# A change to a kernel

A Trainium2 kernel in Tile for eight cores. Each change is traced through the code before it is run; then its result is given, and at the end why.

## The inputs

From the reference program:

~~~python
D_MODEL = 1024
BATCH = 1
SEQ = 256
DEPTH = 2
N_Q_HEADS = 8
N_KV_HEADS = 2
HEAD_DIM = 128
Q_GROUP = N_Q_HEADS // N_KV_HEADS
ATTN_WIDTH = N_Q_HEADS * HEAD_DIM
KV_WIDTH = N_KV_HEADS * HEAD_DIM
ROPE_AXIS_DIM = HEAD_DIM // 2
ROPE_THETA = 10000.0
GRID_W = 64
Q_BLOCK = 128
LRU_WIDTH = D_MODEL
LRU_BLOCKS = 8
LRU_BLOCK_W = LRU_WIDTH // LRU_BLOCKS
CONV_WIDTH = 4
CONV_PAD_LEFT = 2
CONV_PAD_RIGHT = 1
LRU_C = 8.0
N_BRANCHES = 2
IN_WIDTH = ATTN_WIDTH + 2 * KV_WIDTH + 2 * LRU_WIDTH + N_BRANCHES * D_MODEL
D_FF = 2816
N_EXPERTS = 8
TOP_K = 2
EXPERT_FF = 3584
N_DENSE = (DEPTH + 1) // 2
N_MOE = DEPTH // 2
N_MOD = 6
NORM_EPS = 1e-6
kernel_name = "hybrid_rglru_gqa_axialrope_moe_encoder"
~~~

The reference program's inputs, by name, type and shape, before any split over the cores:

~~~text
x: bfloat16 [1, 256, 1024]
c: bfloat16 [1, 1024]
w_mod: bfloat16 [2, 1024, 6144]
b_mod: bfloat16 [2, 6144]
w_in: bfloat16 [2, 1024, 5632]
q_norm_gain: bfloat16 [2, 128]
k_norm_gain: bfloat16 [2, 128]
conv_w: bfloat16 [2, 4, 1024]
conv_b: bfloat16 [2, 1024]
lru_w_a: bfloat16 [2, 2, 8, 128, 128]
lru_b_a: bfloat16 [2, 2, 1024]
lru_w_x: bfloat16 [2, 2, 8, 128, 128]
lru_b_x: bfloat16 [2, 2, 1024]
lru_lambda: bfloat16 [2, 2, 1024]
w_o_attn: bfloat16 [2, 1024, 1024]
w_o_lru: bfloat16 [2, 1024, 1024]
w_out: bfloat16 [2, 1024, 1024]
ffn_w_gate: bfloat16 [1, 1024, 2816]
ffn_w_up: bfloat16 [1, 1024, 2816]
ffn_w_down: bfloat16 [1, 2816, 1024]
router_w: bfloat16 [1, 1024, 8]
router_b: bfloat16 [1, 8]
moe_w_gate: bfloat16 [1, 8, 1024, 3584]
moe_w_up: bfloat16 [1, 8, 1024, 3584]
moe_w_down: bfloat16 [1, 8, 3584, 1024]
final_gain: bfloat16 [1024]
~~~

## The kernel

This version passes the check below. Parts that the changes do not touch are left out, as marked.

~~~python
import math
from contextlib import ExitStack, contextmanager
import numpy as np
import ml_dtypes
import concourse.tile as tile
import concourse.bass as bass
from concourse import mybir
ALL = ("core_a", "core_b", "hbm")
BF = mybir.dt.bfloat16
F32 = mybir.dt.float32
ACT = mybir.ActivationFunctionType
OP = mybir.AluOpType
GROUPS = [list(range(8))]
EPS = 1e-6
P = 128
S = 256
def input_shard_spec():
    return {
        "w_mod": (None, None, ALL),
        "conv_w": (None, None, ALL),
        "conv_b": (None, ALL),
        "lru_w_a": (None, None, ALL, None, None),
# ... lines 23 to 36 left out
def _consts():
# ... lines 38 to 45 left out
    ident = np.eye(128)
# ... lines 47 to 51 left out
    before = np.triu(np.ones((128, 128)), 1)
    rowc = np.arange(256) + 1
    cb = np.concatenate([ident, ones, sel.reshape(128, 64), before, np.tile(rowc, (128, 1))], axis=1).astype(ml_dtypes.bfloat16)
# ... lines 55 to 59 left out
    cf = np.concatenate([ident, np.tile(iota8, (128, 1)), np.full((128, 2), -0.5), blk,
                         np.tile(pick_t, (128, 1)), np.tile(pick_w, (128, 1))], axis=1).astype(np.float32)
    cs = np.concatenate([cos, sin], axis=1).astype(np.float32)
    return cb, cf, cs
def kernel(tc, ins, outs):
    nc = tc.nc
    out = outs[0]
    V, A, G, T, SY = nc.vector, nc.scalar, nc.gpsimd, nc.tensor, nc.sync
# ... lines 68 to 72 left out
    with ExitStack() as es:
# ... lines 74 to 78 left out
        def ps(shape, dt=F32):
            tag = "ps"
            if turn[1]:
                turn[0] += 1
                tag = ("ps", "psb")[turn[0] % 2]
            return ppool[0].tile(shape, dt, name="ps", tag=tag)
        def warm(a, n):
            jp = ppool[0].tile([P, 256], F32, name="warm", tag="warm", bufs=1)
            for _ in range(n):
                T.matmul(jp[:], ident, a, start=True, stop=True)
        bulk = []
        LAG = 4
        def load(o, i, paced=True, after=None):
            d = SY.dma_start(out=o, in_=i)
            if after is not None:
                tc.add_manual_dep(d.ins, after.ins.name,
                                  mybir.DependencyInfo(mybir.DependencyClass.Sync, mybir.DependencyReason.DATA), reason="pace")
            if paced and len(bulk) >= LAG:
                tc.add_manual_dep(d.ins, bulk[-LAG].ins.name,
                                  mybir.DependencyInfo(mybir.DependencyClass.Sync, mybir.DependencyReason.DATA), reason="pace")
            bulk.append(d)
        pend = []
        def later(o, i):
            pend.append((o, i))
        def feed(n, after):
            for j in range(min(n, len(pend))):
                load(*pend.pop(0), after=after if j == 0 else None)
        open_ = []
        @contextmanager
        def exchange(outs):
            with tc.collective(replica_groups=GROUPS, shared_outs=outs, sems=len(outs)) as cc:
                open_.append((cc, iter(cc.sems)))
                yield
                open_.pop()
        def send(dst, src, **pattern):
            cc, it = open_[-1]
            sem = next(it)
            inc = cc.remote_dma_broadcast_einops(dst, src, remote_sem=sem, **pattern)
            cc.wait_inc(sem, inc, acquire=[dst])
        def all_gather(dst, src):
            send(dst, src, repeat="R p f -> S p R f")
        cb = pa.tile([P, 704], BF, name="cb")
        cf = pa.tile([P, 330], F32, name="cf")
        ident, ones = cb[:, 0:128], cb[:, 128:256]
        sel = cb[:, 256:320].rearrange("p (t m) -> p t m", t=2)
        before, iotaS = cb[:, 320:448], cb[:, 448:704]
        identf, iota8, blk = cf[:, 0:128], cf[:, 128:136], cf[:, 138:266]
        mh_t = pa.tile([P, 2], F32, name="mhalf")
        G.memset(mh_t[:], -0.5)
        mhalf = mh_t[:]
        onesf = pa.tile([P, P], F32, name="onesf")
        G.memset(onesf[:], 1.0)
        modT = [pa.tile([P, 8, 6], F32, name=f"modT{l}") for l in range(2)]
        x3k = pa.tile([P, 8, S], BF, name="x3k")
        rwhl = pa.tile([P, 2, 8, 8], BF, name="rwhl")
        lcst = pa.tile([P, 8], F32, name="lcst")
        sc2p = pa.tile([P, 8], F32, name="sc2p")
        giota = pa.tile([P, 4], F32, name="giota")
        Wg, Wu, Wd = {}, {}, {}
        def moe_tile(pool, e, w):
            d, n = ((Wg, "Wg"), (Wu, "Wu"), (Wd, "Wd"))[w]
            d[e] = pool.tile([P, 7, 1024] if w == 2 else [P, 8, 896], BF, name=f"{n}{e}")
        def moe_load(e, w):
            t = (Wg, Wu, Wd)[w][e]
            src = ins[("moe_w_gate", "moe_w_up", "moe_w_down")[w]][0, e]
            for a in range(0, 8 if w < 2 else 7):
                later(t[:, a], src[a * 128:(a + 1) * 128])
# ... lines 146 to 154 left out
        def tmp(shape, dt, name, bufs=1):
            name = share.get(name, name)
            return pw.tile(shape, dt, name=name, tag=name, bufs=bufs)
        rb = {0: pw.tile([8, P], BF, name="rowc"), 8: pw.tile([96, P], BF, name="rowb")}
        rows2 = pw.tile([P, P], BF, name="rows2")
        xtok = pw.tile([P, 2, 1024], BF, name="sq", tag="sq")
        wmod = [pmod.tile([P, 8, 768], BF, name=f"wmod{l}") for l in range(2)]
        SY.dma_start(out=rb[0][:], in_=ins["c"].rearrange("o (k p) -> (o k) p", p=P))
        A.dma_start(out=cb[:], in_=cbd[:, :])
        SY.dma_start(out=xtok[:], in_=ins["x"][0].rearrange("(t p) f -> p t f", p=P))
        A.dma_start(out=rb[8][:], in_=ins["b_mod"].rearrange("l (k p) -> (l k) p", p=P))
# ... lines 166 to 175 left out
        def load_win(l, w, js):
            for j in js:
                for a in (0, 4):
                    (load if l == 0 else later)(w[:, a:a + 4, j, :], ins["w_in"][l, a * 128:(a + 4) * 128, bass.ds(offs[j], 128)].rearrange("(k p) f -> p k f", p=P))
        def load_wo(l, w):
            for i, n in enumerate(["w_o_attn", "w_o_lru", "w_out"]):
                for a in (0, 4):
                    (load if l == 0 else later)(w[:, i, a:a + 4], ins[n][l, a * 128:(a + 4) * 128].rearrange("(k p) f -> p k f", p=P))
        lruw = []
        def load_lru(l):
            w = pw.tile([P, 4, 128], BF, name=f"lruw{l}")
            (load if l == 0 else later)(w[:, 0:2, :], ins["lru_w_a"][l, :, 0].rearrange("d i j -> i d j"))
            (load if l == 0 else later)(w[:, 2:4, :], ins["lru_w_x"][l, :, 0].rearrange("d i j -> i d j"))
            lruw.append(w)
        win0 = pl0.tile([P, 8, 7, 128], BF, name="win0")
        wo0 = pl0.tile([P, 3, 8, 128], BF, name="wo0")
        wfg = pl0.tile([P, 8, 352], BF, name="wfg")
        wfu = pl0.tile([P, 8, 352], BF, name="wfu")
        wfd = pl0.tile([P, 3, 1024], BF, name="wfd")
        cs = pw.tile([P, 512], F32, name="thr", tag="thr")
        cosR, sinR = cs[:, 0:256], cs[:, 256:512]
        grow = pw.tile([P, 2, 2, 128], BF, name="grow")
        rwt = pw.tile([P, 8, 8], BF, name="rwt")
        rbt = pw.tile([P, 8], BF, name="rbt")
# ... lines 200 to 220 left out
        vecs = pw.tile([P, 104], F32, name="vecs")
        def vec_rows(a, b):
            pr = ps([P, 104], BF)
            T.transpose(pr[:, 0:b - a], rb[a][:], ident[0:b - a, 0:b - a])
            return V.tensor_copy(out=vecs[:, a:b], in_=pr[:, 0:b - a])
        vec_rows(0, 8)
        cth = pw.tile([P, 8], F32, name="cth")
        A.activation(out=cth[:], in_=vecs[:, 0:8], func=ACT.Tanh, scale=0.5)
        cact2 = pw.tile([P, 8], F32, name="cact2")
        V.scalar_tensor_tensor(out=cact2[:], in0=cth[:], scalar=1.0, in1=vecs[:, 0:8], op0=OP.add, op1=OP.mult)
        cact = pw.tile([P, 8, 2], BF, name="cact")
        V.tensor_scalar(out=cact[:, :, 0], in0=cact2[:], scalar1=0.5, scalar2=None, op0=OP.mult)
# ... lines 233 to 241 left out
        ss0 = pw.tile([P, 2], F32, name="ss0")
        jnk = pw.tile([P, 2, 1024], BF, name="hT", tag="hT")
        A.activation(out=jnk[:, 0], in_=xtok[:, 0], func=ACT.Square, accum_out=ss0[:, 0:1])
        with tc.issue_after(cact_last.ins):
            x_sq = V.scalar_tensor_tensor(out=jnk[:, 1], in0=xtok[:, 1], scalar=1.0, in1=xtok[:, 1], op0=OP.mult, op1=OP.mult, accum_out=ss0[:, 1:2])
        V.tensor_scalar(out=ss0[:], in0=ss0[:], scalar1=1.0 / 1024, scalar2=EPS, op0=OP.mult, op1=OP.add)
        rs0 = pw.tile([P, 2], F32, name="rs0")
# ... lines 249 to 251 left out
        vec2 = pw.tile([P, 22], F32, name="vec2")
# ... lines 253 to 255 left out
        sp_a = pw.tile([P, 4], F32, name="sp_a")
        V.scalar_tensor_tensor(out=sp_a[:], in0=lam, scalar=-1.0, in1=lam, op0=OP.mult, op1=OP.min)
        sp_e = pw.tile([P, 4], F32, name="sp_e")
        A.activation(out=sp_e[:], in_=sp_a[:], func=ACT.Exp)
        sp_l = pw.tile([P, 4], F32, name="sp_l")
        A.activation(out=sp_l[:], in_=sp_e[:], func=ACT.Ln, bias=1.0)
        sp_m = pw.tile([P, 4], F32, name="sp_m")
        V.tensor_scalar(out=sp_m[:], in0=lam, scalar1=-1.0, scalar2=0.0, op0=OP.mult, op1=OP.max)
        hb = pw.tile([P, 8], F32, name="hb")
        V.tensor_scalar(out=hb[:], in0=vec2[:, 10:18], scalar1=0.5, scalar2=None, op0=OP.mult)
        dg0 = pw.tile([P, 2, 128], F32, name="nm_d", tag="nm_d")
# ... lines 267 to 270 left out
        rsb0 = pw.tile([P, S], F32, name="nm_rsb", tag="nm_rsb")
        A.activation(out=rsb0[:], in_=prw[:], func=ACT.Copy)
# ... lines 273 to 275 left out
        def do_mod(l):
            mine = pw.tile([P, 6], F32, name=f"modmine{l}")
            half = pw.tile([P, 6], F32, name=f"modhalf{l}")
# ... lines 279 to 290 left out
            s_ = pw.tile([P, 2, 8], F32, name=f"sc_{l}")
# ... lines 292 to 294 left out
            b_ = pw.tile([P, 2, 8], BF, name=f"shb_{l}")
# ... lines 296 to 298 left out
            go = pw.tile([P, 6], F32, name=f"gown{l}")
            V.tensor_copy(out=go[:], in_=mf.rearrange("p (t k) -> p t k", k=8)[:, :, bass.ds(pid, 1)].rearrange("p t o -> p (t o)"))
            gh = pw.tile([P, 2], F32, name=f"gh{l}")
# ... lines 302 to 304 left out
        raws = [pw.tile([P, 8, 6], F32, name=f"modraw{l}") for l in range(2)]
# ... lines 306 to 308 left out
        xnT = pw.tile([P, 8, S], F32, name="agol", tag="agol")
        h0 = pw.tile([P, 8, S], BF, name="hT", tag="hT")
# ... lines 311 to 317 left out
        xown = [pw.tile([P, S], F32, name=f"xown{i}") for i in range(2)]
        diag = pw.tile([P, 2, 4, 128], BF, name="diag")
        gcos = pw.tile([P, 2, 2, 2, 128], F32, name="gcos")
        gsin = pw.tile([P, 2, 2, 2, 128], F32, name="gsin")
        def diags(l):
            for j in range(4):
                (V, G)[l].tensor_scalar(out=diag[:, l, j], in0=ident, scalar1=vec2[:, 4 * l + j:4 * l + j + 1], scalar2=None, op0=OP.mult)
        def tables(l):
            for t in range(2):
                for i in range(2):
                    gr = grow[:, i, l, :]
                    (V, G)[l].tensor_tensor(out=gcos[:, l, t, i], in0=cosR[:, t * 128:(t + 1) * 128], in1=gr, op=OP.mult)
                    (V, G)[l].tensor_tensor(out=gsin[:, l, t, i].rearrange("p (a h f) -> p a h f", a=2, h=2),
                                    in0=sinR[:, t * 128:(t + 1) * 128].rearrange("p (a h f) -> p a h f", a=2, h=2),
                                    in1=gr.rearrange("p (a h f) -> p a h f", a=2, h=2)[:, :, ::-1, :], op=OP.mult)
        cur = [0]
        class Fold:
            def __init__(f, x, l, which):
                f.x, f.sc = x, lambda k: sc[l][:, which, k:k + 1]
                f.h = pw.tile([P, 8, S], BF, name="hT", tag="hT")
                f.sq = pw.tile([P, 8, S], BF, name="sq", tag="sq")
                for kk in range(3):
                    A.activation(out=f.sq[:, 2 * kk:2 * kk + 2], in_=x[:, 2 * kk:2 * kk + 2, :], func=ACT.Square)
                for k in range(8):
                    V.tensor_scalar(out=f.h[:, k], in0=x[:, k, :], scalar1=f.sc(k), scalar2=None, op0=OP.mult)
                    if k == 3:
                        V.tensor_tensor(out=f.sq[:, 6:8], in0=x[:, 6:8, :], in1=x[:, 6:8, :], op=OP.mult)
            def low(f):
                f.lo = pw.tile([P, 8, S], BF, name="hlo", tag="hlo")
                for k in range(8):
                    V.scalar_tensor_tensor(out=f.lo[:, k], in0=f.x[:, k, :], scalar=f.sc(k), in1=f.h[:, k], op0=OP.mult, op1=OP.subtract)
# ... lines 349 to 364 left out
            def rows(f):
                prow = ps([P, S])
                T.matmul(prow[:], onesf[:], f.dg[:].rearrange("p t f -> p (t f)"), start=True, stop=True)
                f.rsb = tmp([P, S], F32, "nm_rsb")
                A.activation(out=f.rsb[:], in_=prow[:], func=ACT.Copy)
                pin = ps([1, S])
                for t in range(2):
                    T.matmul(pin[:, t * 128:(t + 1) * 128], f.inv[:, t:t + 1], identf, start=True, stop=True)
                f.irow = tmp([1, S], BF, "nm_ir")
                A.activation(out=f.irow[:], in_=pin[:], func=ACT.Copy)
        def bias_row(l, which, w, n, name):
            r = pw.tile([1, n], BF, name=name)
            for a in range(0, n, 448):
                b = min(n, a + 448)
                p_ = ps([1, 448])
                for k in range(8):
                    T.matmul(p_[:, 0:b - a], shbf[l][:, which, k:k + 1], w(k)[:, a:b], start=(k == 0), stop=(k == 7))
                V.tensor_copy(out=r[:, a:b], in_=p_[:, 0:b - a])
            return r
        up = [None]
        def update(psum, g, nx):
            src, dst = xown[cur[0]], xown[1 - cur[0]]
            xb = tmp([P, S], BF, "xb")
            up[0] = V.scalar_tensor_tensor(out=xb[:], in0=psum[:], scalar=g, in1=src[:], op0=OP.mult, op1=OP.add)
            V.scalar_tensor_tensor(out=dst[:], in0=psum[:], scalar=g, in1=src[:], op0=OP.mult, op1=OP.add)
            cur[0] = 1 - cur[0]
            all_gather(nx[:], xb[:])
            if nx is x3k:
                gate_row()
            else:
                warm(xb[:], 14)
            return nx
        def gate_row():
            dgg = pw.tile([P, 8, 128], F32, name="hlo", tag="hlo")
            for k in range(8):
                G.tensor_scalar(out=dgg[:, k], in0=identf, scalar1=m1f[:, 40 + k:41 + k], scalar2=None, op0=OP.mult)
            for i in range(2):
                pgr = ps([P, 512])
                T.matmul(pgr[:], onesf[:], dgg[:, 4 * i:4 * i + 4].rearrange("p k f -> p (k f)"), start=True, stop=True)
                A.activation(out=g2row[:, i * 512:(i + 1) * 512], in_=pgr[:], func=ACT.Copy)
        def mixer(l, f, h, hlo, win, wo, brow, middle=None):
            agol = pw.tile([P, 2, 8, S], BF, name="agol", tag="agol")
            ag_m = pw.tile([P, 8, S], BF, name="sq", tag="sq")
            nx = x3k if l == 1 else pw.tile([P, 8, S], BF, name="xT", tag="xT", bufs=2)
            outs_ = [agol[:, 0], agol[:, 1], ag_m[:], nx[:]]
            if l == 0:
                outs_.insert(2, raws[1][:])
            with exchange(outs_):
                return mixer_(l, f, h, hlo, win, wo, brow, middle, agol, ag_m, nx)
        def mixer_(l, f, h, hlo, win, wo, brow, middle, agol, ag_m, nx):
            def proj(i, close=True):
                p_ = ps([P, S])
                for k in range(8):
                    T.matmul(p_[:], win[:, k, i, :], h[:, k, :], start=(k == 0), stop=(f is None and k == 7))
                if close:
                    bias(p_, i)
                return p_
            def bias(p_, i):
                if f is not None:
                    T.matmul(p_[:], brow[:, i * 128:(i + 1) * 128], f.irow[:], start=False, stop=True)
# ... lines 425 to 554 left out
            for o_ in last_tanh + [ex]:
                tc.add_manual_dep(sq_.ins, o_.ins.name, mybir.DependencyInfo(mybir.DependencyClass.NoSync, mybir.DependencyReason.DATA), reason="table order")
# ... lines 557 to 583 left out
            for k in range(8):
                T.matmul(pm[:], wo[:, 2, k, :], ag_m[:, k, :], start=(k == 0), stop=(k == 7))
            return update(pm, gown[l][:, 0:1], nx)
        def middle0():
            do_mod(1)
            with tc.issue_after(h_last.ins):
                xot = pw.tile([P, 2, 128], BF, name="xot")
                V.tensor_copy(out=giota[:], in_=iota8[:, bass.ds((pid // 4) * 4, 4)])
                V.tensor_copy(out=xot[:], in_=xtok[:, :, bass.ds(pid * 128, 128)])
                pto = ps([P, S], BF)
                for t in range(2):
                    T.transpose(pto[:, t * 128:(t + 1) * 128], xot[:, t], ident)
                V.tensor_copy(out=xown[0][:], in_=pto[:])
        h0lo = pw.tile([P, 8, S], BF, name="hlo", tag="hlo")
        with tc.issue_after(h_last.ins):
            nsh = pw.tile([P, 8], F32, name="nsh")
# ... lines 600 to 604 left out
        with tc.issue_after(lo_.ins):
            c4 = pw.tile([P, 4], F32, name="c4")
            c4n = pw.tile([P, 4], F32, name="c4n")
# ... lines 608 to 610 left out
            c2 = pw.tile([P, 4], F32, name="c2")
            c2b = pw.tile([P, 4], F32, name="c2b")
# ... lines 613 to 615 left out
            tables(0)
        with tc.issue_after(h_last.ins):
            tables(1)
            diags(1)
# ... lines 620 to 625 left out
        win1 = pb.tile([P, 8, 7, 128], BF, name="win1")
        wo1 = pb.tile([P, 3, 8, 128], BF, name="wo1")
# ... lines 628 to 633 left out
        V.tensor_scalar(out=sc2p[:], in0=m1f[:, 32:40], scalar1=1.0, scalar2=None, op0=OP.add)
        rwf = pw.tile([P, 8, 8], F32, name="rwf")
        V.tensor_tensor(out=rwf[:], in0=rwt[:], in1=sc2p[:].rearrange("p (k o) -> p k o", o=1).broadcast_to([P, 8, 8]), op=OP.mult)
        V.tensor_copy(out=rwhl[:, 0], in_=rwf[:])
        V.tensor_tensor(out=rwhl[:, 1], in0=rwf[:], in1=rwhl[:, 0], op=OP.subtract)
        V.tensor_tensor(out=rwf[:], in0=rwt[:], in1=m1f[:, 24:32].rearrange("p (k o) -> p k o", o=1).broadcast_to([P, 8, 8]), op=OP.mult)
        rss = pw.tile([P, 8], F32, name="rss")
        V.reduce_sum(out=rss[:], in_=rwf[:].rearrange("p k e -> p e k"), axis=mybir.AxisListType.X)
        plc = ps([P, 8])
        T.matmul(plc[:], onesf[:], rss[:], start=True, stop=True)
        V.tensor_tensor(out=lcst[:], in0=plc[:], in1=rbt[:], op=OP.add)
        f = Fold(x1, 0, 1)
        rcv = pw.tile([P, 8, S], BF, name="hlo", tag="hlo")
        x2 = pw.tile([P, 8, S], BF, name="xT", tag="xT", bufs=2)
        ffx = exchange([rcv[:], x2[:]])
        ffx.__enter__()
        hid = pw.tile([P, 3, S], BF, name="fhid")
        gu = []
        def ffn_in(j, br=False):
            w_ = 128 if j < 2 else 96
            for p_, wt, b_ in zip(gu[j], (wfg, wfu), (bfg, bfu)):
                if br:
                    T.matmul(p_[0:w_, :], b_[:, j * 128:j * 128 + w_], f.irow[:], start=False, stop=True)
                else:
                    for k in range(8):
                        T.matmul(p_[0:w_, :], wt[:, k, j * 128:j * 128 + w_], f.h[:, k, :], start=(k == 0), stop=False)
        for j in range(2):
            gu.append([ps([P, S]), ps([P, S])])
            ffn_in(j)
            if j == 0:
                f.stats()
        f.rows()
        for j in range(3):
            w_ = 128 if j < 2 else 96
            if j == 2:
                gu.append([ps([P, S]), ps([P, S])])
                ffn_in(2)
            ffn_in(j, True)
            pg, pu = gu[j]
            g_ = tmp([P, S], F32, "t1_q", 2)
            V.tensor_tensor(out=g_[0:w_], in0=pg[0:w_], in1=f.rsb[0:w_], op=OP.mult)
            th = tmp([P, S], F32, f"gt{j % 2}")
            A.activation(out=th[0:w_], in_=g_[0:w_], func=ACT.Tanh, scale=0.5)
            u_ = tmp([P, S], F32, "t2_q", 2)
            V.tensor_tensor(out=u_[0:w_], in0=pu[0:w_], in1=f.rsb[0:w_], op=OP.mult)
            V.tensor_tensor(out=u_[0:w_], in0=u_[0:w_], in1=g_[0:w_], op=OP.mult)
            V.scalar_tensor_tensor(out=hid[0:w_, j, :], in0=th[0:w_], scalar=1.0, in1=u_[0:w_], op0=OP.add, op1=OP.mult)
        part = pw.tile([P, 8, S], BF, name="hT", tag="hT")
        for o in range(4):
            pd = ps([P, 2, S])
            for i in range(2):
                for j in range(3):
                    w_ = 128 if j < 2 else 96
                    T.matmul(pd[:, i], wfd[0:w_, j, (2 * o + i) * 128:(2 * o + i + 1) * 128], hid[0:w_, j, :], start=(j == 0), stop=(j == 2))
            if o % 2 == 0:
                V.tensor_copy(out=part[:, 2 * o:2 * o + 2, :], in_=pd[:])
            else:
                part_ = A.activation(out=part[:, 2 * o:2 * o + 2, :], in_=pd[:], func=ACT.Copy)
        send(rcv[:], part[:], rearrange="R p S f -> S p R f")
        feed(2, part_)
        brow = bias_row(1, 0, lambda k: win1[:, k].rearrange("p a f -> p (a f)"), 896, "brow")
        psum = ps([P, S])
        for r in range(8):
            T.matmul(psum[:], ident, rcv[:, r, :], start=(r == 0), stop=(r == 7))
        update(psum, gown[0][:, 1:2], x2)
        ffx.__exit__(None, None, None)
        pl_cm.__exit__(None, None, None)
        pm1 = es.enter_context(tc.sbuf_pool(name="pm1", bufs=1, side="left", reuse_waits="tile"))
        g2row = pm1.tile([P, 1024], BF, name="g2row")
# ... lines 703 to 712 left out
        ppool[0] = pp
        turn[1] = True
        pc_ = es.enter_context(tc.sbuf_pool(name="pc", bufs=1, side="left", reuse_waits="tile"))
        def ct(shape, dt, name, bufs=1):
            return pc_.tile(shape, dt, name=name, tag=name, bufs=bufs)
        for e in (2, 3):
            for w in range(3):
                moe_tile(pc_, e, w)
                moe_load(e, w)
        feed(len(pend), up[0])
        xo = ct([P, 8, 32], BF, "xo")
        V.tensor_copy(out=xo[:], in_=x3k[:, :, bass.ds(pid * 32, 32)])
# ... lines 725 to 729 left out
        for t in range(2):
            for i in range(2):
                for k in range(8):
                    T.matmul(pl[:, t], xp[:, k, t], rwhl[:, i, k], start=(i == 0 and k == 0), stop=(i == 1 and k == 7))
        ss = ct([P, 2], F32, "ss")
        xtk = ct([P, 2, 1024], BF, "xtk")
        rs = ct([P, 2], F32, "rs")
        pts = []
        for t in range(2):
            p_ = ps([P, 1024], BF)
            for k in range(8):
                T.transpose(p_[:, k * 128:(k + 1) * 128], xp[:, k, t], ident)
            A.activation(out=xtk[:, t], in_=p_[:], func=ACT.Square, accum_out=ss[:, t:t + 1])
            pts.append(p_)
        jp = ps([P, S])
        for _ in range(20):
            T.matmul(jp[:], ident, x3k[:, 0], start=True, stop=True)
        V.tensor_scalar(out=ss[:], in0=ss[:], scalar1=1.0 / 1024, scalar2=EPS, op0=OP.mult, op1=OP.add)
        G.tensor_tensor(out=rs[:], in0=ss[:], in1=mhalf, op=OP.pow)
        A.activation(out=xtk[:, 0], in_=pts[0][:], func=ACT.Copy, scale=rs[:, 0:1])
        lg = ct([P, 2, 8], F32, "lg")
        m8 = ct([P, 2, 8], F32, "m8")
# ... lines 752 to 757 left out
        V.tensor_copy(out=ixf[:], in_=ix[:, :, 0:2])
# ... lines 759 to 762 left out
        M = ct([P, 2, 4], BF, "M")
        V.tensor_tensor(out=M[:], in0=hit[:, 0], in1=hit[:, 1], op=OP.add)
        V.tensor_scalar(out=xtk[:, 1], in0=pts[1][:], scalar1=rs[:, 1:2], scalar2=None, op0=OP.mult)
        pcm = ps([P, 3, 4])
        T.matmul(pcm[:, 0], before, M[:, 0], start=True, stop=True)
        T.matmul(pcm[:, 1], ones, M[:, 0], start=True, stop=False)
        T.matmul(pcm[:, 1], before, M[:, 1], start=False, stop=True)
        T.matmul(pcm[:, 2], ones, M[:, 0], start=True, stop=False)
        T.matmul(pcm[:, 2], ones, M[:, 1], start=False, stop=True)
        s1 = ct([P, 2, 4], BF, "s1")
        V.scalar_tensor_tensor(out=s1[:], in0=pcm[:, 0:2], scalar=1.0, in1=M[:], op0=OP.add, op1=OP.mult)
        def bW(a, w):
            return a.rearrange("p t (e o) -> p t e o", o=1).broadcast_to([P, a.shape[1], a.shape[2], w])
        def one_hot(dst, w, first, e0=0, n=4):
            for t in range(2):
                V.tensor_tensor(out=dst[:, t:t + 1], in0=iotaS[:, first:first + w].rearrange("p (o e s) -> p o e s", o=1, e=1).broadcast_to([P, 1, n, w]),
                                in1=bW(s1[:, t:t + 1, e0:e0 + n], w), op=OP.is_equal)
        pick = lambda i: cf[0:1, 266 + 32 * i:298 + 32 * i].rearrange("p (a b e) -> p a b e", a=4, b=2)
        cmp_ = ct([1, 4, 2, 4], F32, "cmp")
        V.tensor_tensor(out=cmp_[:], in0=pcm[0:1, 2:3, :].rearrange("p (o q) e -> p o q e", o=1).broadcast_to([1, 4, 2, 4]), in1=pick(0), op=OP.is_gt)
        V.tensor_tensor(out=cmp_[:], in0=cmp_[:], in1=pick(1), op=OP.mult)
        sm = ct([1, 4], F32, "sm")
        V.reduce_sum(out=sm[:], in_=cmp_[:].rearrange("p a b e -> p a (b e)"), axis=mybir.AxisListType.X)
        nh = ct([1, 1], F32, "nh")
        V.scalar_tensor_tensor(out=nh[:], in0=sm[:, 1:2], scalar=1.5, in1=sm[:, 3:4], op0=OP.is_gt, op1=OP.add)
        V.scalar_tensor_tensor(out=nh[:], in0=sm[:, 2:3], scalar=0.5, in1=nh[:], op0=OP.is_gt, op1=OP.mult)
        V.scalar_tensor_tensor(out=nh[:], in0=nh[:], scalar=4.0, in1=sm[:, 0:1], op0=OP.mult, op1=OP.add)
        V.scalar_tensor_tensor(out=nh[:], in0=sm[:, 2:3], scalar=12.0, in1=nh[:], op0=OP.mult, op1=OP.max)
        il = ct([1, 1], mybir.dt.int32, "il")
        V.tensor_scalar(out=il[:], in0=nh[:], scalar1=24.0, scalar2=None, op0=OP.min)
        ARMS = 25
        ET = mybir.EngineType
        engs = [ET.PE, ET.Activation, ET.DVE]
        sel_ = nc.values_load(il[0:1, 0:1], engines=engs, min_val=0, max_val=ARMS - 1)
        swi = {g: sel_ for g in engs}
        tc.switch_hint(swi, ARMS, label="moe")
        oh = ct([P, 2, 4, 128], BF, "oh")
        one_hot(oh, 128, 0)
        df = ct([P, 2, 1], F32, "df")
        V.tensor_tensor(out=df[:], in0=m8[:, :, 0:1], in1=m8[:, :, 1:2], op=OP.subtract)
        dth = ct([P, 2, 1], F32, "dth")
        A.activation(out=dth[:], in_=df[:], func=ACT.Tanh, scale=0.5)
        cw = ct([P, 2, 4], F32, "cw")
        V.tensor_tensor(out=cw[:], in0=hit[:, 0], in1=hit[:, 1], op=OP.subtract)
        V.tensor_tensor(out=cw[:], in0=cw[:], in1=dth[:].broadcast_to([P, 2, 4]), op=OP.mult)
        V.tensor_tensor(out=cw[:], in0=cw[:], in1=M[:], op=OP.add)
        V.tensor_scalar(out=cw[:], in0=cw[:], scalar1=0.25, scalar2=None, op0=OP.mult)
        sh2 = m1f[:, 24:32]
        def gather(dst, hot, w, n_e=4):
            n = n_e * w
            for k in range(8):
                p_ = ps([P, n])
                for t in range(2):
                    T.matmul(p_[:], xtk[:, t, k * 128:(k + 1) * 128], hot[:, t].rearrange("p e s -> p (e s)"), start=(t == 0), stop=(t == 1))
                if k % 2 == 0:
                    A.activation(out=dst[:, k, 0:n], in_=p_[:], func=ACT.Identity, scale=sc2p[:, k:k + 1], bias=sh2[:, k:k + 1])
                else:
                    V.tensor_scalar(out=dst[:, k, 0:n], in0=p_[:], scalar1=sc2p[:, k:k + 1], scalar2=sh2[:, k:k + 1], op0=OP.mult, op1=OP.add)
        def weights(dst, hot, w, es_=(0, 1, 2, 3)):
            n = len(es_)
            cwo = ct([P, 2, n, 128], BF, "mt1")
            V.tensor_tensor(out=cwo[:, :, :, 0:w], in0=hot[:], in1=bW(cw[:, :, es_[0]:es_[-1] + 1], w), op=OP.mult)
            p_ = ps([w, n, 2, 128], BF)
            for e in range(n):
                for t in range(2):
                    T.transpose(p_[:, e, t], cwo[:, t, e, 0:w], ident)
            V.tensor_copy(out=dst, in_=p_[:])
        hs = ct([P, 8, 512], BF, "hs")
        gather(hs, oh, 128)
        C = ct([P, 4, 2, 128], BF, "C")
        weights(C[:], oh, 128)
        yp = x3k[:].rearrange("p k s -> p (k s)").rearrange("p (t f) -> p t f", t=2)
        def split(n, w):
            m = -(-n // (512 // w))
            return [(n * i // m, n * (i + 1) // m) for i in range(m)]
        def inner(e, he, w):
            hid = ct([P, 7, 128], BF, "hid", 2)
            for a, b in split(7, w):
                pg, pu = ps([P, b - a, w]), ps([P, b - a, w])
                for p_, wt in ((pg, Wg), (pu, Wu)):
                    for j in range(a, b):
                        for k in range(8):
                            T.matmul(p_[:, j - a], wt[e][:, k, j * 128:(j + 1) * 128], he[:, k, 0:w], start=(k == 0), stop=(k == 7))
                th = ct([P, 512], F32, "oh")[:, 0:(b - a) * w].rearrange("p (j s) -> p j s", s=w)
                A.activation(out=th, in_=pg[:], func=ACT.Tanh, scale=0.5)
                t1 = ct([P, 512], F32, "mt1")[:, 0:(b - a) * w].rearrange("p (j s) -> p j s", s=w)
                V.scalar_tensor_tensor(out=t1, in0=th, scalar=1.0, in1=pg[:], op0=OP.add, op1=OP.mult)
                V.tensor_tensor(out=hid[:, a:b, 0:w], in0=t1, in1=pu[:], op=OP.mult)
            return hid
        def down(e, ys, w, hid):
            for i in range(2):
                py = ps([w, 4, 128])
                for j in range(7):
                    T.matmul(py[:], hid[:, j, 0:w], Wd[e][:, j, i * 512:(i + 1) * 512], start=(j == 0), stop=(j == 6))
                if i == 0:
                    A.activation(out=ys[0:w, 0:4], in_=py[:], func=ACT.Copy)
                else:
                    V.tensor_copy(out=ys[0:w, 4:8], in_=py[:])
        def experts(jobs):
            wait = None
            for e, he, _, w, ys in jobs:
                hid = inner(e, he, w)
                if wait:
                    down(*wait)
                wait = (e, ys, w, hid)
            down(*wait)
        def scatter(jobs, accs=None, first=True, last=True):
            for hf in range(2):
                for t in range(2):
                    acc = accs[2 * t + hf] if accs else ps([P, 512])
                    for i, (e, _, C_, w, ys) in enumerate(jobs):
                        T.matmul(acc[:], C_[0:w, t], ys[0:w, 4 * hf:4 * hf + 4], start=(first and i == 0), stop=(last and i == len(jobs) - 1))
                    if last:
                        V.tensor_tensor(out=yp[:, t, hf * 512:(hf + 1) * 512], in0=acc[:], in1=g2row[:, hf * 512:(hf + 1) * 512], op=OP.mult)
        def job(e, w):
            he = hs[:, :, e * 128:(e + 1) * 128]
            return (e, he, C[:, e], w, he)
        pxq = ps([P, 256])
        for q in range(4):
            for i in range(2):
                T.matmul(pxq[32 * q:32 * q + 32, i * 128:(i + 1) * 128], xo[:, 2 * q + i, :], ident, start=True, stop=True, tile_position=(0, 32 * q))
        xq = ct([P, 256], BF, "xq")
        A.activation(out=xq[:], in_=pxq[:], func=ACT.Copy)
        gain = ct([P, 256], BF, "gain")
        for q in range(4):
            SY.dma_start(out=gain[32 * q:32 * q + 32], in_=ins["final_gain"][q * 256:(q + 1) * 256].rearrange("(o f) -> o f", o=1).broadcast_to([32, 256]))
        for arm in tc.Switch(swi, ARMS, hint="moe"):
            turn[1] = arm < 24
            if arm < 16:
                jobs = [job(e, 128 if (arm >> e) & 1 else 64) for e in range(4)]
            elif arm < 24:
                h = arm % 4
                jobs = [job(e, 128 if e == h or arm >= 20 else 64) for e in range(4)]
                ohx = ct([P, 2, 1, 64], BF, "ohx")
                one_hot(ohx, 64, 128, h, 1)
                Cx = ct([64, 1, 2, 128], BF, "Cx")
                weights(Cx[:], ohx, 64, (h,))
                hx = ct([P, 8, 64], BF, "hx")
                gather(hx, ohx, 64, 1)
                jobs.append((h, hx, Cx[:, 0], 64, xtk[:, 0].rearrange("p (d f) -> p d f", d=8)))
            else:
                jobs = [job(e, 128) for e in range(4)]
                accs = [pp.tile([P, 512], F32, name="acc", tag="psb") for _ in range(4)]
                experts(jobs)
                scatter(jobs, accs, True, False)
                oh2 = ct([P, 2, 4, 128], BF, "oh")
                one_hot(oh2, 128, 128)
                weights(C[:], oh2, 128)
                gather(hs, oh2, 128)
            experts(jobs)
            if arm < 24:
                scatter(jobs)
            else:
                scatter(jobs, accs, False, True)
        turn[1] = True
        for hf in range(2):
            send(yr[hf][:], yp[:, :, hf * 512:(hf + 1) * 512], rearrange="R (S b) t f -> S (R b) t f")
        tail.__exit__(None, None, None)
        pf = ps([P, 256])
        T.matmul(pf[:], ident, xq[:], start=True, stop=False)
        for q in range(4):
            for t in range(2):
                T.matmul(pf[32 * q:32 * q + 32, :], sel[:, t, :], yr[q // 2][:, t, (q % 2) * 256:(q % 2) * 256 + 256], start=False, stop=(t == 1), tile_position=(0, 32 * q))
        st = ct([P, 1], F32, "st")
        junk = ct([P, 512], F32, "mt1")[:, 0:256]
        A.activation(out=junk, in_=pf[:], func=ACT.Square, accum_out=st[:])
        prf = ps([P, 1])
        T.matmul(prf[:], blk, st[:], start=True, stop=True)
        rf = ct([P, 1], F32, "rf")
        V.tensor_scalar(out=rf[:], in0=prf[:], scalar1=1.0 / 1024, scalar2=EPS, op0=OP.mult, op1=OP.add)
        G.tensor_tensor(out=rf[:], in0=rf[:], in1=mhalf[:, 0:1], op=OP.pow)
        fo = ct([P, 4, 2, 128], BF, "C")[:, 0:1].rearrange("p a b c -> p (a b c)")
        V.scalar_tensor_tensor(out=fo, in0=pf[:], scalar=rf[:], in1=gain[:], op0=OP.mult, op1=OP.mult)
        fall = Wg[3][:, 0:8, 0:256]
        with exchange([fall]):
            all_gather(fall, fo)
        o_ = out[0].rearrange("(r p) (q f) -> q p r f", p=32, q=4)
        for q in range(4):
            (SY, A)[q % 2].dma_start(out=o_[q], in_=fall[32 * q:32 * q + 32])
~~~

## The check

Each version is built for the chip and then run in the instruction-level simulator with its race detector on. The run must end, and the outputs must be finite and agree with the reference within bounds. A version can fail by a data race, a semaphore race, a deadlock, NaN or inf, wrong values, a read of memory that it has not written, or a refusal by the build. The simulator fills memory that was never written with NaN and refuses most reads of bytes that still belong to an earlier tile. Tile gives a tile its slot at its first write; tiles of one tag take their slots in the order in which the code first writes them, while other ready work may be reordered; a deadlock over slots is found when the kernel is built.

## Change 1, to the kernel above

~~~diff
--- before.py
+++ after.py
@@ -789,7 +789,7 @@
         V.scalar_tensor_tensor(out=nh[:], in0=nh[:], scalar=4.0, in1=sm[:, 0:1], op0=OP.mult, op1=OP.add)
         V.scalar_tensor_tensor(out=nh[:], in0=sm[:, 2:3], scalar=12.0, in1=nh[:], op0=OP.mult, op1=OP.max)
         il = ct([1, 1], mybir.dt.int32, "il")
-        V.tensor_scalar(out=il[:], in0=nh[:], scalar1=24.0, scalar2=None, op0=OP.min)
+        il_ = V.tensor_scalar(out=il[:], in0=nh[:], scalar1=24.0, scalar2=None, op0=OP.min)
         ARMS = 25
         ET = mybir.EngineType
         engs = [ET.PE, ET.Activation, ET.DVE]
@@ -797,7 +797,8 @@
         swi = {g: sel_ for g in engs}
         tc.switch_hint(swi, ARMS, label="moe")
         oh = ct([P, 2, 4, 128], BF, "oh")
-        one_hot(oh, 128, 0)
+        with tc.issue_after(il_.ins):
+            one_hot(oh, 128, 0)
         df = ct([P, 2, 1], F32, "df")
         V.tensor_tensor(out=df[:], in0=m8[:, :, 0:1], in1=m8[:, :, 1:2], op=OP.subtract)
         dth = ct([P, 2, 1], F32, "dth")
@@ -818,24 +819,19 @@
                     A.activation(out=dst[:, k, 0:n], in_=p_[:], func=ACT.Identity, scale=sc2p[:, k:k + 1], bias=sh2[:, k:k + 1])
                 else:
                     V.tensor_scalar(out=dst[:, k, 0:n], in0=p_[:], scalar1=sc2p[:, k:k + 1], scalar2=sh2[:, k:k + 1], op0=OP.mult, op1=OP.add)
-        def weights(dst, hot, w, es_=(0, 1, 2, 3)):
-            n = len(es_)
-            cwo = ct([P, 2, n, 128], BF, "mt1")
-            V.tensor_tensor(out=cwo[:, :, :, 0:w], in0=hot[:], in1=bW(cw[:, :, es_[0]:es_[-1] + 1], w), op=OP.mult)
-            p_ = ps([w, n, 2, 128], BF)
-            for e in range(n):
-                for t in range(2):
-                    T.transpose(p_[:, e, t], cwo[:, t, e, 0:w], ident)
-            V.tensor_copy(out=dst, in_=p_[:])
+        def combine(hot, w, tag, e0=0, n=4):
+            cwo = ct([P, 2, n, w], BF, tag)
+            V.tensor_tensor(out=cwo[:], in0=hot[:], in1=bW(cw[:, :, e0:e0 + n], w), op=OP.mult)
+            return cwo
         hs = ct([P, 8, 512], BF, "hs")
         gather(hs, oh, 128)
-        C = ct([P, 4, 2, 128], BF, "C")
-        weights(C[:], oh, 128)
+        cwo = combine(oh, 128, "mt1")
+        C = ct([P, 5, 2, 128], BF, "C")
         yp = x3k[:].rearrange("p k s -> p (k s)").rearrange("p (t f) -> p t f", t=2)
         def split(n, w):
             m = -(-n // (512 // w))
             return [(n * i // m, n * (i + 1) // m) for i in range(m)]
-        def inner(e, he, w):
+        def inner(e, he, w, thb, t1b):
             hid = ct([P, 7, 128], BF, "hid", 2)
             for a, b in split(7, w):
                 pg, pu = ps([P, b - a, w]), ps([P, b - a, w])
@@ -843,40 +839,83 @@
                     for j in range(a, b):
                         for k in range(8):
                             T.matmul(p_[:, j - a], wt[e][:, k, j * 128:(j + 1) * 128], he[:, k, 0:w], start=(k == 0), stop=(k == 7))
-                th = ct([P, 512], F32, "oh")[:, 0:(b - a) * w].rearrange("p (j s) -> p j s", s=w)
+                th, t1 = (v[:, 0:(b - a) * w].rearrange("p (j s) -> p j s", s=w) for v in (thb, t1b))
                 A.activation(out=th, in_=pg[:], func=ACT.Tanh, scale=0.5)
-                t1 = ct([P, 512], F32, "mt1")[:, 0:(b - a) * w].rearrange("p (j s) -> p j s", s=w)
                 V.scalar_tensor_tensor(out=t1, in0=th, scalar=1.0, in1=pg[:], op0=OP.add, op1=OP.mult)
                 V.tensor_tensor(out=hid[:, a:b, 0:w], in0=t1, in1=pu[:], op=OP.mult)
             return hid
-        def down(e, ys, w, hid):
+        def down(e, he, w, hid, ys, r0):
+            if w == 128:
+                for i in range(2):
+                    py = ps([P, 4, 128])
+                    for j in range(7):
+                        T.matmul(py[:], hid[:, j], Wd[e][:, j, i * 512:(i + 1) * 512], start=(j == 0), stop=(j == 6))
+                    if i == 0:
+                        A.activation(out=ys[:, 0:4], in_=py[:], func=ACT.Copy)
+                    else:
+                        V.tensor_copy(out=ys[:, 4:8], in_=py[:])
+                return
+            py = ps([P, 8, w])
+            for d in range(8):
+                for j in range(7):
+                    T.matmul(py[:, d], Wd[e][:, j, d * 128:(d + 1) * 128], hid[:, j, 0:w], start=(j == 0), stop=(j == 6))
+            A.activation(out=he[:, :, 0:w], in_=py[:], func=ACT.Copy)
+        def turned(e, he, w, hid, ys, r0):
+            if w == 128:
+                return
             for i in range(2):
-                py = ps([w, 4, 128])
-                for j in range(7):
-                    T.matmul(py[:], hid[:, j, 0:w], Wd[e][:, j, i * 512:(i + 1) * 512], start=(j == 0), stop=(j == 6))
+                pt = ps([P, 4, 128])
+                for d in range(4):
+                    T.matmul(pt[r0:r0 + w, d], he[:, 4 * i + d, 0:w], ident, start=True, stop=True, tile_position=(0, r0))
                 if i == 0:
-                    A.activation(out=ys[0:w, 0:4], in_=py[:], func=ACT.Copy)
+                    A.activation(out=ys[r0:r0 + w, 0:4], in_=pt[r0:r0 + w], func=ACT.Copy)
                 else:
-                    V.tensor_copy(out=ys[0:w, 4:8], in_=py[:])
-        def experts(jobs):
-            wait = None
-            for e, he, _, w, ys in jobs:
-                hid = inner(e, he, w)
-                if wait:
-                    down(*wait)
-                wait = (e, ys, w, hid)
-            down(*wait)
-        def scatter(jobs, accs=None, first=True, last=True):
+                    V.tensor_copy(out=ys[r0:r0 + w, 4:8], in_=pt[r0:r0 + w])
+        def experts(jobs, thb, t1b):
+            units, half = [], None
+            lst = []
+            for e, he, cw_, w in jobs:
+                if w == 64 and half is not None:
+                    u, r0, half = half, 64, None
+                    units[u][2] = 128
+                else:
+                    u, r0 = len(units), 0
+                    units.append([u, he if he.shape[-1] == 128 else xtk[:, 0].rearrange("p (d f) -> p d f", d=8), w])
+                    half = u if w == 64 else half
+                lst.append((e, he, w, units[u][1], r0, cw_, u))
+            def places():
+                pc = {}
+                for e, he, w, ys, r0, cw_, u in lst:
+                    if r0 == 0:
+                        pc[u] = ps([P, 2, 128])
+                    for t in range(2):
+                        T.matmul(pc[u][r0:r0 + w, t], cw_[:, t], ident, start=True, stop=True, tile_position=(0, r0))
+                    if r0 + w == units[u][2]:
+                        V.tensor_copy(out=C[0:units[u][2], u], in_=pc[u][0:units[u][2]])
+            pipe = []
+            for i, (e, he, w, ys, r0, _, _) in enumerate(lst):
+                pipe.append((e, he, w, inner(e, he, w, thb, t1b), ys, r0))
+                if i > 0:
+                    down(*pipe[i - 1])
+                else:
+                    places()
+                if i > 1:
+                    turned(*pipe[i - 2])
+            down(*pipe[-1])
+            if len(pipe) > 1:
+                turned(*pipe[-2])
+            turned(*pipe[-1])
+            return units
+        def scatter(units, accs=None, first=True, last=True):
             for hf in range(2):
                 for t in range(2):
                     acc = accs[2 * t + hf] if accs else ps([P, 512])
-                    for i, (e, _, C_, w, ys) in enumerate(jobs):
-                        T.matmul(acc[:], C_[0:w, t], ys[0:w, 4 * hf:4 * hf + 4], start=(first and i == 0), stop=(last and i == len(jobs) - 1))
+                    for i, (u, ys, n) in enumerate(units):
+                        T.matmul(acc[:], C[0:n, u, t], ys[0:n, 4 * hf:4 * hf + 4], start=(first and i == 0), stop=(last and i == len(units) - 1))
                     if last:
                         V.tensor_tensor(out=yp[:, t, hf * 512:(hf + 1) * 512], in0=acc[:], in1=g2row[:, hf * 512:(hf + 1) * 512], op=OP.mult)
         def job(e, w):
-            he = hs[:, :, e * 128:(e + 1) * 128]
-            return (e, he, C[:, e], w, he)
+            return (e, hs[:, :, e * 128:(e + 1) * 128], cwo[:, :, e, 0:w], w)
         pxq = ps([P, 256])
         for q in range(4):
             for i in range(2):
@@ -888,32 +927,30 @@
             SY.dma_start(out=gain[32 * q:32 * q + 32], in_=ins["final_gain"][q * 256:(q + 1) * 256].rearrange("(o f) -> o f", o=1).broadcast_to([32, 256]))
         for arm in tc.Switch(swi, ARMS, hint="moe"):
             turn[1] = arm < 24
-            if arm < 16:
-                jobs = [job(e, 128 if (arm >> e) & 1 else 64) for e in range(4)]
-            elif arm < 24:
+            if arm < 24:
                 h = arm % 4
-                jobs = [job(e, 128 if e == h or arm >= 20 else 64) for e in range(4)]
-                ohx = ct([P, 2, 1, 64], BF, "ohx")
-                one_hot(ohx, 64, 128, h, 1)
-                Cx = ct([64, 1, 2, 128], BF, "Cx")
-                weights(Cx[:], ohx, 64, (h,))
-                hx = ct([P, 8, 64], BF, "hx")
-                gather(hx, ohx, 64, 1)
-                jobs.append((h, hx, Cx[:, 0], 64, xtk[:, 0].rearrange("p (d f) -> p d f", d=8)))
+                jobs = [job(e, 128 if ((arm >> e) & 1 if arm < 16 else (e == h or arm >= 20)) else 64) for e in range(4)]
+                if arm >= 16:
+                    ohx = ct([P, 2, 1, 64], BF, "ohx")
+                    one_hot(ohx, 64, 128, h, 1)
+                    cwx = combine(ohx, 64, "cwx", h, 1)
+                    hx = ct([P, 8, 64], BF, "hx")
+                    gather(hx, ohx, 64, 1)
+                    jobs.insert(h + 1, (h, hx[:], cwx[:, :, 0], 64))
+                free = xtk[:, 1] if arm >= 16 else xtk[:].rearrange("p t f -> p (t f)")
+                if arm >= 16:
+                    scatter(experts(jobs, free.bitcast(F32), ct([P, 512], F32, "oh")))
+                else:
+                    scatter(experts(jobs, free[:, 0:1024].bitcast(F32), free[:, 1024:2048].bitcast(F32)))
             else:
-                jobs = [job(e, 128) for e in range(4)]
                 accs = [pp.tile([P, 512], F32, name="acc", tag="psb") for _ in range(4)]
-                experts(jobs)
-                scatter(jobs, accs, True, False)
-                oh2 = ct([P, 2, 4, 128], BF, "oh")
+                thb = ct([P, 512], F32, "oh")
+                scatter(experts([job(e, 128) for e in range(4)], thb, thb), accs, True, False)
+                oh2 = thb[:].bitcast(BF).rearrange("p (t e s) -> p t e s", t=2, e=4)
                 one_hot(oh2, 128, 128)
-                weights(C[:], oh2, 128)
+                V.tensor_tensor(out=cwo[:], in0=oh2, in1=bW(cw[:], 128), op=OP.mult)
                 gather(hs, oh2, 128)
-            experts(jobs)
-            if arm < 24:
-                scatter(jobs)
-            else:
-                scatter(jobs, accs, False, True)
+                scatter(experts([job(e, 128) for e in range(4)], thb, thb), accs, False, True)
         turn[1] = True
         for hf in range(2):
             send(yr[hf][:], yp[:, :, hf * 512:(hf + 1) * 512], rearrange="R (S b) t f -> S (R b) t f")
@@ -931,7 +968,7 @@
         rf = ct([P, 1], F32, "rf")
         V.tensor_scalar(out=rf[:], in0=prf[:], scalar1=1.0 / 1024, scalar2=EPS, op0=OP.mult, op1=OP.add)
         G.tensor_tensor(out=rf[:], in0=rf[:], in1=mhalf[:, 0:1], op=OP.pow)
-        fo = ct([P, 4, 2, 128], BF, "C")[:, 0:1].rearrange("p a b c -> p (a b c)")
+        fo = ct([P, 5, 2, 128], BF, "C")[:, 0:1].rearrange("p a b c -> p (a b c)")
         V.scalar_tensor_tensor(out=fo, in0=pf[:], scalar=rf[:], in1=gain[:], op0=OP.mult, op1=OP.mult)
         fall = Wg[3][:, 0:8, 0:256]
         with exchange([fall]):
~~~

### Trace

1. The diff, in order.
 - `il_ =` names the DVE min that writes `il`. `one_hot(oh, 128, 0)` moves under `tc.issue_after(il_.ins)`.
 - `weights` becomes `combine`, which only makes the weighted one-hot `cwo`; tag "mt1" before the Switch, "cwx" in arms 16-23.
 - `C` grows to `[P, 5, 2, 128]` and is now written inside the arms.
 - `inner` takes its scratch as arguments `thb`, `t1b`.
 - `down` splits by width; new `turned`, `units` and `places`; `scatter` runs over units.
 - `job` carries a `cwo` slice. In the arms, scratch comes from `xtk` or tag "oh", the extra job is inserted at `h + 1`, and arm 24 reuses `thb` as `oh2`.
 - `fo` takes the new `C` shape.

2. `issue_after`. Can the edge make a cycle? `one_hot` reads `s1` and `iotaS`; `il` comes from `pcm`, `nh` and `sm`, none of which needs `oh`. Both are DVE work and the code already writes them in that order, so the edge points forward.

3. Space. `C` goes from 2048 to 2560 bytes per partition. `Cx` (1\*2\*128\*2 = 512) goes and `cwx` (2\*64\*2 = 256) comes. "mt1" and "oh" stay at 2048. The net is +256 bytes; the pool total cannot be formed from the printed lines.

4. Pairing, arm 0 (all w=64). e0: `half` is None, so u=0, r0=0, units[0]=[0, he0, 64], half=0. e1: u=0, r0=64, half=None, `units[0][2] = 128`. e2 opens unit 1 and e3 closes it. Arm 15: four units of 128. Arm 6 (bits 1, 2 set): e0 opens unit 0, e1 and e2 take units 1 and 2, e3 closes unit 0 at r0=64. Arm 1: e0 is unit 0, e1 and e2 share unit 1, e3 stands alone with n=64. Arms 20-23: four 128s plus one 64 give u up to 4, the fifth plane of `C`. Arm 16: one 128 and two pairs. Every index fits.

5. `places`. `pc[u] = ps([P, 2, 128])` is 1 KiB of F32. In arm 0, e0 writes rows 0:64 and e1 rows 64:128, with column position r0. Does the second job's `start=True` harm the first? By the Trainium skill's PSUM page, the clear covers the bank times the quadrants written, and clears only bits. Rows 64:128 are other quadrants, and t=1 after t=0 only clears bits of finished data. No group accumulates here, so the values stand. The product with `ident` is the transpose of `cwo[:, t, e, 0:w]`, as the old `T.transpose` gave.

6. Is `pc[u]` copied when complete? The test is `r0 + w == units[u][2]`, with final sizes since `units` is already built. Arm 0, e0: 64 against 128, no copy; e1: 128, copy of 128 rows. Lone 64 in arm 1: 64 = 64, copy of `[0:64]`. Width 128: copied at once. In arm 6 `pc[0]` stays open while `pc[1]` and `pc[2]` are made and drained, then the PE fills its upper half. The open tile waits for no later tile of its tag, only for PE work on `cwo` and `ident`. Tags alternate, so at most two `pc` tiles share one; the passing `inner` already holds a pair, and arm 24 holds four "psb" tiles, so the later tiles do not need the slot of `pc[0]`.

7. `down` at w=64. `ps([P, 8, 64])` is 8\*64\*4 = 2048 bytes, one bank. Group d closes at j=6 before group d+1 opens with `start`; the clear touches no data of closed groups. The stationary operand is `Wd[e][:, j, d*128:(d+1)*128]` and the moving one `hid[:, j, 0:64]`, so the output is model dim by token. `inner` wrote `hid[:, 0:7, 0:64]`: split(7, 64) is the one range (0,7), 448 columns. For w=128 it is (0,3) and (3,7), at most 512 columns, and `hid[:, j]` is fully written.

8. `he` and `ys` alias for the first of a pair. Does `turned` destroy what it has yet to read? For i=0 it reads `he[:, 0..3, 0:64]` and writes `ys[0:64, 0:4]`; for i=1 it reads `he[:, 4..7]`, and the first write covered only planes 0:4. Each copy follows the matmuls through `pt`. The second job writes rows 64:128 of the same planes. Could that come before the first job's he is read over all partitions? The pipe is inner(i), down(i-1), turned(i-2), so turned(e0) is written before turned(e1) and Tile tracks the WAR on `hs`. In arm 0: turned(0) at i=2, turned(1) at i=3, then turned(2), turned(3) after the loop. In arm 6, e3's `turned` comes last, after turned(0). The bytes remain intact for each reader.

9. 128-wide units. `down` writes `ys` = own `he` after `inner` has read it, and no other job reads that slice. `hid` has two slots: inner(2) needs the slot of hid 0, whose reader down(0) is written at i=1. The cycle cannot form.

10. The extra job. `hx[:]` has last dim 64, so if it opens a unit, `ys` is `xtk[:, 0]` as `[P, 8, 128]`. Arm 16 (h=0): job 0 is 128, hx opens unit 1, job 1 takes its rows 64:128. Arm 17: job 0 (64) opens unit 0, job 1 is 128, hx closes unit 0, then jobs 2 and 3 pair. Arm 18: jobs 0 and 1 pair, job 2 is 128, hx opens, job 3 closes. `gather(hx, ...)` reads `xtk` before any write of it. The `thb` scratch is `xtk[:, 1]`, 1024 BF = 512 F32, apart from `xtk[:, 0]`.

11. Scratch in arms 0-15: the two halves of `xtk`, 512 F32 each. `he.shape[-1]` is always 128 there, so no `ys` lies in `xtk`, and the last `gather` reading `xtk` precedes the Switch. `th` is written by ScalarE before `t1` reads it, over the same columns.

12. Arm 24. `thb` serves as both `th` and `t1`: the DVE op reads and writes the same F32 element positions, with `pg` as its one PSUM input. Then `oh2` views `thb` as 1024 BF; `one_hot` writes all of it, `cwo` is recomputed after the first `places` read it, and `gather` refills `hs` after the first `scatter` read it. The second round rewrites `C` after that scatter. `xtk` is not overwritten here, so the second `gather` sees the tokens. The four accumulators stay open in "psb" banks while all other tiles use "ps".

13. `C` is created before the Switch but first written within an arm. Can another arm read it unwritten? Every arm calls `experts`, and `places` writes `C[0:n, u]` before `scatter` reads `C[0:n, u, t]` with the same n. How Tile carries a slot first taken in one arm to its siblings is not printed, and the Trainium skill does not say. The `fo` tile of tag "C" follows the last scatter.

14. Tags "mt1" and "oh". `cwo` holds "mt1" through the Switch, and no arm asks for "mt1" any more; `junk` comes after it. The arm tiles of "oh" are first written after `gather` and `combine` have read the outer `oh`. No wait is left without its release.

15. Legality. PSUM writes are F32 from TensorE; the copies at partition 64 read and write the same start; `combine` has both SBUF inputs at partition 0; GpSimd has no work in the arms, whose engines are PE, ScalarE and DVE. `bitcast` is new to the printed code, on contiguous even-length ranges.

16. Weighing. No line traced yields a wrong value, an unwritten read or a cycle. The riskiest new access is the upper-half write of `ys`, closed by the turned(i-2) order. The remaining doubt is `C` taking its slot inside an arm. The forecast is a pass.

Verdict before the run: it passes the check (chance of passing: 77 in 100).

### Result

The version passed the check.

## Why change 1 passed

A near version deadlocked:

~~~text
concourse.bass_interp.DeadlockException: Deadlock detected!
Tile mt1_20683 (needed by I-20684, InstTensorTensor from kernel.py::824) is waiting for a slot of tag 'mt1' (without tag= or offset=, a tile's tag is its name) of pool 'pc' (bufs=1); all of that tag's slots are held by mt1_1735.
Tile oh_20717 (needed by I-20769, InstActivation from kernel.py::843) is waiting for a slot of tag 'oh' (without tag= or offset=, a tile's tag is its name) of pool 'pc' (bufs=1); all of that tag's slots are held by oh_20680.
If the tiles on a line above must be live at the same time, raise bufs= for their tag or give some of them another tag.
[cut]
~~~

From that version to this one:

~~~diff
--- before.py
+++ after.py
@@ -915,6 +915,6 @@
                     if last:
                         V.tensor_tensor(out=yp[:, t, hf * 512:(hf + 1) * 512], in0=acc[:], in1=g2row[:, hf * 512:(hf + 1) * 512], op=OP.mult)
-        def job(e, w, c=None):
-            return (e, hs[:, :, e * 128:(e + 1) * 128], (cwo if c is None else c)[:, :, e, 0:w], w)
+        def job(e, w):
+            return (e, hs[:, :, e * 128:(e + 1) * 128], cwo[:, :, e, 0:w], w)
         pxq = ps([P, 256])
         for q in range(4):
@@ -947,10 +947,9 @@
                 thb = ct([P, 512], F32, "oh")
                 scatter(experts([job(e, 128) for e in range(4)], thb, thb), accs, True, False)
-                oh2 = ct([P, 2, 4, 128], BF, "oh")
+                oh2 = thb[:].bitcast(BF).rearrange("p (t e s) -> p t e s", t=2, e=4)
                 one_hot(oh2, 128, 128)
-                cw2 = combine(oh2, 128, "mt1")
+                V.tensor_tensor(out=cwo[:], in0=oh2, in1=bW(cw[:], 128), op=OP.mult)
                 gather(hs, oh2, 128)
-                thb = ct([P, 512], F32, "oh")
-                scatter(experts([job(e, 128, cw2) for e in range(4)], thb, thb), accs, False, True)
+                scatter(experts([job(e, 128) for e in range(4)], thb, thb), accs, False, True)
         turn[1] = True
         for hf in range(2):
~~~

The place most likely to break is arm 24's second round, which needs new combine weights while `cwo` still holds the single "mt1" slot. `cwo` is written before the Switch, and every arm reads it through `job`, which returns `cwo[:, :, e, 0:w]`.

The passing version rewrites that tile in place, `V.tensor_tensor(out=cwo[:], in0=oh2, ...)`, so no arm asks for "mt1". The near version had `cw2 = combine(oh2, 128, "mt1")` there. Its message says `mt1_20683`, needed by I-20684, waits for the slot held by `mt1_1735`, with bufs=1. The message does not name the tiles' variables. By the hunk headers, line 824 is the `tensor_tensor` of `combine`, and the only arm call of it with "mt1" makes `cw2`, so `mt1_20683` is `cw2` and the holder `mt1_1735` is `cwo`. The release of `cwo` likely comes only after the Switch, since all arms read it.

The second line is likely a consequence: `oh_20680`, likely `oh2`, is read by the blocked `combine`, so its slot cannot go to the second `thb`, `oh_20717`. The `bitcast` view of `thb` removes that request too.

The rule, from the message, is that a tile waits while its tag's only slot is held. In the kernel before the change, arms did take "mt1", but the outer weights tile was last read before the Switch, by the transposes in `weights`.

On a chip. No chip run of this version is shown, and a pass in the simulator leaves that open.

The trace in hindsight. Step 14 decided it: "`cwo` holds "mt1" through the Switch, and no arm asks for "mt1" any more". Step 12 had found the in-place rewrite.

Step 6 is false in "at most two `pc` tiles share one". Arms 20 to 23 make five units, and five alternating tiles put three on one tag. In arm 24 the tags do not alternate at all, since `turn[1]` is false there, and its four `pc` tiles in each round all use "ps". The passing result shows that no slot deadlock follows; in those arms every `pc` tile is copied out at once.

Step 13 rested on unseen builder behaviour for `C`, first written inside an arm. The pass settles that doubt for the build and for the arms that the simulator ran; it also settles the unformed space total of step 3.

To carry over. When a tile written before a Switch becomes a tile the arms read, check that no arm asks for another tile of the same single-slot tag; an in-place rewrite or a view of the held tile asks for none.
